# A change to a kernel

A Trainium2 kernel in Tile. Each change is traced through the code before it is run; then its result is given, and at the end why.

## The inputs

From the reference program:

~~~python
D_MODEL = 1024
BATCH = 1
SEQ = 512
DEPTH = 1
DEC_BATCH = 8
DEC_SEQ = 8
PAST_LEN = 1024
PAGE_SIZE = 128
ATTN_GROUPS = ((128, 1), (512, 4), (2048, 16))
N_GROUPS = 3
HEADS_PER_GROUP = 4
ATTN_HEAD_DIM = 128
N_ATTN_HEADS = N_GROUPS * HEADS_PER_GROUP
ATTN_QKV_W = N_ATTN_HEADS * ATTN_HEAD_DIM
ATTN_OUT_W = HEADS_PER_GROUP * ATTN_HEAD_DIM
BAND_BLOCK = 128
HG_EXPAND = 128
HG_HEADS = D_MODEL // HG_EXPAND
HG_DK = HG_EXPAND
HG_DV = D_MODEL // HG_HEADS
HG_W = HG_HEADS * HG_DK
HG_CHUNK = 64
D_FF = 4 * D_MODEL
SPLITS = [ATTN_QKV_W, 2 * ATTN_QKV_W, 3 * ATTN_QKV_W,
          3 * ATTN_QKV_W + HG_W, 3 * ATTN_QKV_W + 2 * HG_W, 3 * ATTN_QKV_W + 3 * HG_W,
          3 * ATTN_QKV_W + 4 * HG_W, 3 * ATTN_QKV_W + 4 * HG_W + D_MODEL]
N_IN = 3 * ATTN_QKV_W + 4 * HG_W + 2 * D_MODEL
DN_ALPHA = (2 * DEPTH) ** 0.25
DN_BETA = (8 * DEPTH) ** -0.25
LN_EPS = 1e-5
RMS_EPS = 1e-6
kernel_name = "hybrid_dilated_attn_hgrn2_decoder_step"
F32 = jnp.float32
~~~

## The kernel

This version passes the check below. Parts that the changes do not touch are left out, as marked.

~~~python
import math
from collections import deque
from contextlib import ExitStack
import numpy as np
import concourse.bass as bass
import concourse.tile as tile
from concourse import mybir
from concourse._compat import with_exitstack
F32 = mybir.dt.float32
F32R = mybir.dt.float32r
U8 = mybir.dt.uint8
AF = mybir.ActivationFunctionType
OP = mybir.AluOpType
AX = mybir.AxisListType
D = 1024
KT = D // 128
NP = 512
NB = 8
NTK = 8
NS = NB * NTK
NT = NP + NS
HF = NT // 2
NH = 4
DIL = (1, 4, 16)
CACHE = (128, 512, 1024)
NEG = -1.0e30
ALPHA = 2.0 ** 0.25
LN_EPS = 1e-5
RMS_EPS = 1e-6
QSCALE = 128.0 ** -0.5
SLOPES = (2.0 ** (-8.0 * np.arange(1, 13, dtype=np.float32) / 12)).astype(np.float32).reshape(3, 4)
C_ID, C_M0, C_M1, C_M2, C_SBC, C_SBN, C_BM, C_END = 0, 128, 384, 512, 640, 1024, 1384, 1392
LEVELS = (0, 1, 2, 4, 8, 16, 32, 64)
ROWS = {"b_ada": 0, "b_up": 48, "ln1_g": 80, "ln1_b": 88, "b_down": 96, "lb_param": 104, "hg_norm_w": 120}
def shape_constants():
# ... lines 36 to 43 left out
    for g in range(3):
        for p in range(128):
# ... lines 46 to 61 left out
            for t2 in range(NTK):
                d = t - t2
                if d >= 0 and d % DIL[g] == 0:
                    row[56 + t2] = -sl * np.float32(d)
            c[p, C_SBN + g * 120:C_SBN + (g + 1) * 120] = row
    for p in range(NS):
        c[p, C_BM + p // NTK] = 1.0
    m = np.zeros((128, 8, 128), np.float32)
    for n, h in enumerate(LEVELS):
        if h == 0:
            m[:, n] = i == j
# ... lines 73 to 75 left out
class Side:
    def __init__(self, lanes):
        self.lanes = {n: deque() for n in lanes}
        self.ready = {n: 0.0 for n in lanes}
        self.turn = deque(lanes)
        self.now = 0.0
        self.credit = 0.0
    def add(self, lane, gen):
        self.lanes[lane].append(gen)
    def busy(self, lanes=None):
        return any(self.lanes[n] for n in (lanes or self.lanes))
    def run(self, n):
        try:
            c, d = next(self.lanes[n][0])
        except StopIteration:
            self.lanes[n].popleft()
            return
        self.now += c
        self.credit -= c
        self.ready[n] = self.now + d
    def pump(self, main, rho):
        self.now += main
        self.credit = min(self.credit + main * rho, 2500.0)
        for _ in range(len(self.turn)):
            n = self.turn[0]
            self.turn.rotate(-1)
            if self.credit > 0 and self.lanes[n] and self.ready[n] <= self.now:
                self.run(n)
    def drain(self, lanes=None, until=None):
        names = [n for n in self.turn if lanes is None or n in lanes]
        while any(self.lanes[n] for n in names) and not (until and until()):
            n = min((n for n in names if self.lanes[n]), key=lambda n: self.ready[n])
            self.now = max(self.now, self.ready[n])
            self.run(n)
@with_exitstack
def decoder_step(ctx, tc, I, O):
    nc = tc.nc
    consts = ctx.enter_context(tc.tile_pool(name="consts", bufs=1))
    pages = ctx.enter_context(tc.tile_pool(name="pages", bufs=76))
    small = ctx.enter_context(tc.tile_pool(name="small", bufs=2))
    dram = ctx.enter_context(tc.tile_pool(name="dram", bufs=1, space=bass.MemoryType.DRAM))
    psum = ctx.enter_context(tc.tile_pool(name="psum", bufs=2, space=bass.MemoryType.PSUM))
    ctx.enter_context(tc.manual_schedule())
    V, A, G, PE, SP = nc.vector, nc.scalar, nc.gpsimd, nc.tensor, nc.sync
    side = Side(("p", "s0", "s1", "r"))
    def page(shape, name, dtype=F32):
        return pages.tile(shape, dtype, name=name, tag="page")
    def bank(shape, tag, bufs=2):
        return psum.tile(shape, F32, name=tag, tag=tag, bufs=bufs)
    def tiny(shape, name, bufs=2):
        return small.tile(shape, F32, name=name, tag=name, bufs=bufs)
    V_ADA, V_BUP, V_L1G, V_L1B, V_BD, V_HN = (ROWS[n] for n in ("b_ada", "b_up", "ln1_g", "ln1_b", "b_down", "hg_norm_w"))
    ctile = consts.tile([72, 128], F32, name="ctile")
    SP.dma_start(ctile, I["c_rows"])
    cst = consts.tile([128, C_END], F32, name="cst")
    SP.dma_start(cst, I["cst"])
    ident = cst[:, C_ID:C_ID + 128]
    vecs = consts.tile([128, 128], F32, name="vecs")
    SP.dma_start(vecs, I["rows"])
    xtm = []
    for b in range(5):
        rows = 128 if b < 4 else NS
        ps_ = []
        for e in range(2):
            t = page([128, 512], "xtm")
            src = I["x_prompt"][0, b * 128:(b + 1) * 128] if b < 4 else I["x_sample"].rearrange("b t d -> (b t) d")
            SP.dma_start(t[:rows], src[:, e * 512:(e + 1) * 512])
            ps_.append(t)
        xtm.append(ps_)
    lm = consts.tile([128, 8, 128], U8, name="lm")
    ones_s = consts.tile([128, 32], F32, name="ones_s")
    G.memset(ones_s, 1.0 / D)
    comb = consts.tile([128, 128], F32, name="comb")
    G.memset(comb, 1.0 / 32)
    epsl = consts.tile([128, 1], F32, name="epsl")
    G.memset(epsl, LN_EPS)
    epsr = consts.tile([128, 1], F32, name="epsr")
    G.memset(epsr, RMS_EPS)
    units = []
    def unit(src, row0, nk, col0, W, blocks):
        units.append(dict(src=src, row0=row0, nk=nk, col0=col0, W=W, blocks=blocks, pages=None))
    load_q = deque()
    live_pages = [0]
    NW = [32]
    def load_more():
        while load_q:
            u, k0 = load_q[0]
            if live_pages[0] + 1 > NW[0]:
                return
            load_q.popleft()
            kk = 512 // u["W"]
            t = page([128, kk, u["W"]], "wraw")
            r0 = u["row0"] + k0 * 128
            SP.dma_start(t, u["src"][r0:r0 + kk * 128, u["col0"]:u["col0"] + u["W"]].rearrange("(k p) n -> p k n", p=128))
            u.setdefault("pg", {})
            for q in range(kk):
                u["pg"][k0 + q] = t[:, q, :]
            live_pages[0] += 1
    def split(u, j):
        if u.get("plain"):
            return
        nk = u["nk"]
        load_more()
        u.setdefault("w", {})
        hi = [page([128, 4, 128], "whi", F32R) for _ in range(nk // 4)]
        lo = [page([128, 4, 128], "wlo", F32R) for _ in range(nk // 4)]
        kk = 512 // u["W"]
        for k in range(0, nk, kk):
            if kk == 1:
                srcs = [(u["pg"][k][:, j * 128:(j + 1) * 128], hi[k // 4][:, k % 4], lo[k // 4][:, k % 4])]
            else:
                srcs = [(u["pg"][k + q][:, j * 128:(j + 1) * 128], hi[k // 4][:, (k + q) % 4], lo[k // 4][:, (k + q) % 4])
                        for q in range(kk)]
            for s, a, b in srcs:
                A.activation(a, s, AF.Copy)
                V.tensor_sub(b, s, a)
        u["w"][j] = (hi, lo)
        if j == len(u["blocks"]) - 1:
            live_pages[0] -= nk * u["W"] // 512
            load_more()
    rho = [0.65]
    def mm_part(w, nk, xs, h, ps, ks):
        hi, lo = w
        seq = [(hi, 0), (hi, 1), (lo, 0)]
        n = 0
        for k in ks:
            for m, (ww, xi) in enumerate(seq):
                PE.matmul(ps, ww[k // 4][:, k % 4], xs[xi][k][:, h * HF:(h + 1) * HF],
                          start=(k == 0 and m == 0), stop=(k == nk - 1 and m == 2))
                n += 1
                if n % 8 == 0 and n < 3 * len(ks):
                    side.pump(8 * 123.0, rho[0])
    def mm_half(w, nk, xs, h, ps):
        mm_part(w, nk, xs, h, ps, range(nk))
    def run_block(u, j):
        blk = u["blocks"][j]
        for h in range(2):
            ps = bank([128, HF], "lin")
            mm_half(u["w"][j], u["nk"], blk["x"], h, ps)
            blk["evac"](h, ps)
            side.pump(8 * 123.0, rho[0])
        u["w"].pop(j)
        if blk.get("after"):
            blk["after"]()
    def hv(t, h):
        return t[:, h * HF:(h + 1) * HF]
    cT = consts.tile([128, KT, 32], F32, name="cT")
    G.memset(cT, 0.0)
    csg = consts.tile([72, 128], F32, name="csg")
    A.activation(csg, ctile, AF.Sigmoid)
# ... lines 226 to 228 left out
    PE.transpose(pv[:, 0:128], vecs, ident)
    V.tensor_copy(cT[:, :, 0:9], pv[:, 128:200].rearrange("p (k n) -> p k n", n=9))
    vT = consts.tile([128, 128], F32, name="vT")
    V.tensor_copy(vT, pv[:, 0:128])
    def vcol(off, k):
        return vT[:, off + k:off + k + 1]
    lbt = consts.tile([128, 4, 8], F32, name="lbt")
    lb0, lb1 = (vT[:, ROWS["lb_param"] + 8 * e:ROWS["lb_param"] + 8 * e + 8] for e in range(2))
    V.tensor_max(lbt[:, 0], lb0, lb1)
    V.tensor_sub(lbt[:, 1], lb0, lbt[:, 0])
    V.tensor_sub(lbt[:, 2], lb1, lbt[:, 0])
    A.activation(lbt[:, 1:3], lbt[:, 1:3], AF.Exp)
    V.tensor_add(lbt[:, 3], lbt[:, 1], lbt[:, 2])
    V.reciprocal(lbt[:, 3], lbt[:, 3])
    V.tensor_mul(lbt[:, 0], lbt[:, 1], lbt[:, 3])
    V.tensor_scalar(lbt[:, 1], lbt[:, 0], -1.0, 1.0, op0=OP.mult, op1=OP.add)
    mod = consts.tile([128, 48, 9], F32, name="mod")
    def ada_unit(s):
        u = dict(src=I["w_ada"][0], row0=0, nk=8, col0=s * 512, W=512, blocks=[None], plain=True, s=s)
        units.append(u)
    def run_ada(u):
        s = u["s"]
        load_more()
        pa = bank([128, 512], "tr")
        for k in range(KT):
            q = k % 4
            PE.matmul(pa[32 * q:32 * q + 32], cT[:, k], u["pg"][k], start=(k < 4), stop=(k >= 4), skip_group_check=True)
        live_pages[0] -= 8
        load_more()
        ma = page([128, 512], "moda")
        A.activation(ma, pa, AF.Copy)
        pm = bank([128, 4, 128], "tr")
        for jj in range(4):
            PE.transpose(pm[:, jj], ma[:, jj * 128:(jj + 1) * 128], ident)
        c0 = s * 4
        mt = tiny([128, 4, 9], "mt")
        m = mod[:, c0:c0 + 4]
        V.tensor_copy(mt, pm[:, :, 0:9])
        for q in range(1, 4):
            V.tensor_add(mt, mt, pm[:, :, 32 * q:32 * q + 9])
        V.tensor_add(m, mt, vT[:, c0:c0 + 4, None].to_broadcast([128, 4, 9]))
        if s in (2, 3, 8, 9):
            V.tensor_scalar(m, m, 1.0, None, op0=OP.add)
    def mcol(part, k):
        return mod[:, part * 8 + k, 0:1]
    def msam(part, k):
        return mod[:, part * 8 + k, 1:9][:, :, None].to_broadcast([128, NB, NTK])
    def sm(ap):
        return ap.rearrange("p (b t) -> p b t", t=NTK)
    w_in = I["w_in"][0]
    QKV = 1536
# ... lines 280 to 284 left out
    Hg_hi, Hg_lo = [None] * 8, [None] * 8
    Mg_hi, Mg_lo = [None] * 8, [None] * 8
    qs = [consts.tile([128, NH, NS], F32, name=f"qs{g}") for g in range(2)]
    ks = [consts.tile([128, NH, NS], F32, name=f"ks{g}") for g in range(2)]
    vs = [consts.tile([128, NH, NS], F32, name=f"vs{g}") for g in range(2)]
    vns = [None, None]
    Qf = [consts.tile([128, NH, 32], F32, name=f"Qf{i}") for i in range(2)]
# ... lines 292 to 294 left out
    stat_p = consts.tile([128, 3, 4, 2, NH], F32, name="stat_p")
    stat_s = consts.tile([128, 3, 2, NB], F32, name="stat_s")
    G.memset(stat_s, 0.0)
    osc = [dram.tile([NH, NP, 128], F32, name=f"osc{g}") for g in range(2)]
    ssc = [dram.tile([NP, 8], F32, name=f"ssc{g}") for g in range(2)]
    xsc = dram.tile([KT, 128, NT], F32, name="xsc")
    ssam = dram.tile([3, NB, 128, 128], F32, name="ssam")
# ... lines 302 to 309 left out
    def toks(t, g, c):
        return t[:, c * 128:(c + 1) * 128] if g == 0 else t[:, c:NP:4]
    def tokens_out(g, kv, tm, h):
        dst = out_p[g][0, 0, :, kv, h, :]
        if g == 0:
            G.dma_start(dst, tm[:, 3])
        else:
            G.dma_start(dst.rearrange("(i r) d -> i r d", r=4), tm)
    def prompt_att(g, h):
        q, k, v = qt.pop((g, h)), kt_.pop((g, h)), vt.pop((g, h))
        sl = float(SLOPES[g, h])
        Mx = cst[:, cmask[g]:cmask[g] + (256 if g == 0 else 128)]
# ... lines 322 to 324 left out
        vtm = page([128, 4, 128], "vtm")
        A.activation(vtm, vp, AF.Copy)
        yield 436, 0
        kp = bank([128, 4, 128], "tr")
# ... lines 329 to 341 left out
        if g == 0:
            P = [page([128, 2, 256], "P") for _ in range(2)]
            sp = bank([128, 2, 256], "att")
            PE.matmul(sp[:, 0, 128:256], q[:, 0:128], k[:, 0:128], start=True, stop=True)
            PE.matmul(sp[:, 1], q[:, 128:256], k[:, 0:256], start=True, stop=True)
            V.scalar_tensor_tensor(P[0][:, 0, 128:], Mx[:, 128:], sl, sp[:, 0, 128:], op0=OP.mult, op1=OP.add)
            V.scalar_tensor_tensor(P[0][:, 1], Mx, sl, sp[:, 1], op0=OP.mult, op1=OP.add)
            yield 640, 0
            sp = bank([128, 2, 256], "att")
            PE.matmul(sp[:, 0], q[:, 256:384], k[:, 128:384], start=True, stop=True)
            PE.matmul(sp[:, 1], q[:, 384:512], k[:, 256:512], start=True, stop=True)
            V.scalar_tensor_tensor(P[1], Mx[:, None, :].to_broadcast([128, 2, 256]), sl, sp, op0=OP.mult, op1=OP.add)
            V.tensor_reduce(nm[:, 0:1], P[0][:, 0, 128:], axis=AX.X, op=OP.max)
# ... lines 355 to 357 left out
        else:
            P = page([128, 4, 128], "P")
            sp = bank([128, 4, 128], "att")
            for c in range(4):
                PE.matmul(sp[:, c], toks(q, g, c), toks(k, g, c), start=True, stop=True)
            V.scalar_tensor_tensor(P, Mx[:, None, :].to_broadcast([128, 4, 128]), sl, sp, op0=OP.mult, op1=OP.add)
            V.tensor_reduce(nm, P, axis=AX.X, op=OP.max)
# ... lines 365 to 376 left out
        PT = []
        for a in range(0, len(pairs), 4):
            n = min(4, len(pairs) - a)
            tp = bank([128, 4, 128], "tr")
            for b in range(n):
                PE.transpose(tp[:, b], pairs[a + b][2], ident)
            t = page([128, 4, 128], "PT")
            A.activation(t[:, :n], tp[:, :n], AF.Copy)
            PT += [t[:, b] for b in range(n)]
            yield 109 * n, 800
        op = bank([128, 4, 128], "att")
        for n, (c, kc, _) in enumerate(pairs):
            first = n == 0 or pairs[n - 1][0] != c
            last = n == len(pairs) - 1 or pairs[n + 1][0] != c
            PE.matmul(op[:, c], PT[n], vtm[:, kc], start=first, stop=last)
        ot = page([128, 4, 128], "Op")
        V.tensor_copy(ot, op)
        yield 218 * len(pairs), 0
        if g == 0:
            O0[h] = ot
# ... lines 397 to 402 left out
        if att_done[0] == 12:
            side.add("p", prompt_merge())
    def merge_weights(st, n):
        w = tiny([128, 3, n], f"mw{n}")
        t = tiny([128, 2, n], f"mt{n}")
        M, L = t[:, 0], t[:, 1]
        V.tensor_tensor(M, st[:, 0, 0], st[:, 1, 0], op=OP.min)
        V.tensor_tensor(M, M, st[:, 2, 0], op=OP.min)
        for g in range(3):
            V.tensor_sub(w[:, g], M, st[:, g, 0])
# ... lines 413 to 421 left out
    def prompt_merge():
# ... lines 423 to 426 left out
        for g in (1, 2):
            sg = tiny([128, 4, 8], "sgl")
            SP.dma_start(sg, ssc[g - 1].rearrange("(c i) x -> i c x", i=128))
            sgs.append(sg)
        def load(h):
            og = [O0[h]]
            for g in (1, 2):
                t = page([128, 4, 128], "og")
                SP.dma_start(t, osc[g - 1][h].rearrange("(c i) d -> i c d", i=128))
                og.append(t)
            return og
# ... lines 438 to 460 left out
    def attn_page(h):
        if attn[h] is None:
            attn[h] = page([128, NT], "attn")
        return attn[h]
    def kv_load(g, b, r):
        src, dst = cache_in[g][0, b], out_s[g][0, b]
        tiles = page([128, 512], "kvK"), page([128, 512], "kvV")
# ... lines 468 to 481 left out
    def new_out(g):
        base = CACHE[g] - (8 if g < 2 else 0)
        vns[g % 2] = page([NS, NH * 128], "vns")
        for x, (src, dst) in enumerate(((ks[g % 2], page([NS, NH * 128], "kns")), (vs[g % 2], vns[g % 2]))):
            tp = bank([64, NH, 128], "tr")
            for h in range(NH):
                PE.transpose(tp[:, h], src[:, h], ident)
            V.tensor_copy(dst, tp.rearrange("p h d -> p (h d)"))
            G.dma_start(out_s[g][0, :, base:base + 8, x].rearrange("b t h d -> b t (h d)"), dst)
    def sample_att(g, lane):
# ... lines 492 to 494 left out
        loaded = {}
        def load():
            if todo:
                b, r = todo.popleft()
                loaded[b, r] = kv_load(g, b, r)
# ... lines 500 to 504 left out
        for _ in range(ahead_n):
# ... lines 506 to 508 left out
        qf, qm, pm = Qf[lane], Qm[lane], Pm[lane]
        def spread(dst, src):
            if g == 0:
                V.tensor_copy(dst[:, :, 0, 0:8], src)
                return
            step = 33 if g == 1 else 34
            for u in range(2):
                off = 4 * u if g == 1 else u
                V.tensor_copy(dst.rearrange("p h r t -> p h (r t)")[:, :, off:off + 3 * step + 1:step],
                              src[:, :, 4 * u:4 * u + 4] if g == 1 else src[:, :, u:8:2])
# ... lines 519 to 598 left out
    def q_block(g, h):
        t = page([128, NT], "qT")
        qt[g, h] = t
        if g == 0 and h == 0:
            side.drain(("s0", "s1"), lambda: sam_done[0] >= 2)
        def evac(hf, ps):
            A.activation(hv(t, hf), ps, AF.Copy, scale=QSCALE)
            if hf:
                V.tensor_copy(qs[g % 2][:, h], t[:, NP:NT])
        return dict(x=u_x, evac=evac)
    def lazy(maker):
        st = {}
        def evac(hf, ps):
            if not hf:
                st["b"] = maker()
            st["b"]["evac"](hf, ps)
        def after():
            if st["b"].get("after"):
                st["b"]["after"]()
        return dict(x=u_x, evac=evac, after=after)
    def k_block(g, h):
        t = page([128, NT], "kT")
        kt_[g, h] = t
        def evac(hf, ps):
            V.tensor_copy(hv(t, hf), ps)
            if hf:
                V.tensor_copy(ks[g % 2][:, h], t[:, NP:NT])
        return dict(evac=evac)
# ... lines 627 to 629 left out
        def evac(hf, ps):
            A.activation(hv(t, hf), ps, AF.Copy)
            if hf:
                V.tensor_copy(vs[g % 2][:, h], t[:, NP:NT])
        def after():
            side.add("p", prompt_att(g, h))
            if h == NH - 1:
                side.add("s0", sample_att(g, 0))
                side.add("s1", sample_att(g, 1))
        return dict(evac=evac, after=after)
    def bind(f, *a):
        return lazy(lambda: f(*a))
# ... lines 642 to 654 left out
    Asam = [consts.tile([64, 64], F32, name=f"Asam{i}") for i in range(2)]
    qrm = [consts.tile([128, NB, 32], F32, name=f"qrm{i}") for i in range(2)]
    for t in Asam + qrm:
        G.memset(t, 0.0)
    msq = consts.tile([128, 8, 5], F32, name="msq")
    G.memset(msq, 1.0)
    rstd = consts.tile([128, 8, 5], F32, name="rstd")
    oraw = {}
    hg_done = [0]
    def hq_block(h):
        t = page([128, NT], "hq")
        sg = page([128, NT], "sig")
        hq[h] = t
        def evac(hf, ps):
            A.activation(hv(sg, hf), ps, AF.Sigmoid)
            V.tensor_mul(hv(t, hf), ps, hv(sg, hf))
        return dict(evac=evac)
    def hf_block(h):
        t = page([128, NT], "hf")
        k = page([128, NT], "hk")
        hf_[h], hk[h] = t, k
        def evac(hf, ps):
            A.activation(hv(t, hf), ps, AF.Sigmoid)
            if hf:
                V.tensor_scalar(t, t, lbt[:, 1, h:h + 1], lbt[:, 0, h:h + 1], op0=OP.mult, op1=OP.add)
                V.tensor_scalar(k, t, -1.0, 1.0, op0=OP.mult, op1=OP.add)
        return dict(evac=evac)
    def hi_block(h):
        t = page([128, NT], "hv")
        hvv[h] = t
        def evac(hf, ps):
            A.activation(hv(t, hf), ps, AF.Copy)
        def after():
            side.add("p", hgrn(h))
        return dict(evac=evac, after=after)
    def ho_block(h):
        t = page([128, NT], "hso")
        sg = page([128, NT], "sig")
        hso[h] = t
        def evac(hf, ps):
            A.activation(hv(sg, hf), ps, AF.Sigmoid)
            V.tensor_mul(hv(t, hf), ps, hv(sg, hf))
        return dict(evac=evac)
    def s0_load(h):
        t = [page([128, 4, 128], "S0") for _ in range(2)]
        for e in range(2):
            SP.dma_start(t[e], I["state_hgrn"][0, 4 * e:4 * e + 4, h].rearrange("b k v -> k b v"))
        return t
    S0n = {}
    def hgrn(h):
# ... lines 705 to 713 left out
        T = page([128, NT], "T")
# ... lines 715 to 730 left out
        vsm = tiny([64, 128], "vsm")
        A.activation(vsm, vp, AF.Copy)
        yield 545, 0
        vm = [page([64, 4, 128], "vm") for _ in range(2)]
        for e in range(2):
            G.tensor_mul(vm[e], vsm[:, None, :].to_broadcast([64, 4, 128]),
                         cst[0:64, C_BM + 4 * e:C_BM + 4 * e + 4, None].to_broadcast([64, 4, 128]))
        for n, lv in enumerate(LEVELS):
            qq = q if lv == 0 else qr
            ap_ = bank([128, 4, 128], "att")
            for c in range(4):
                PE.matmul(ap_[:, c], k[:, c * 128:(c + 1) * 128], qq[:, c * 128:(c + 1) * 128], start=True, stop=True)
            cost = 872
            if lv <= 4:
                sA = bank([64, 64], "tr")
                PE.matmul(sA, k[:, NP:NT], qq[:, NP:NT], start=True, stop=True)
                cost += 213
            if lv:
# ... lines 749 to 763 left out
        ktm = page([128, 4, 128], "hktm")
        A.activation(ktm, kp, AF.Copy)
        kp = bank([64, 128], "tr")
        PE.transpose(kp, k[:, NP:NT], ident)
        ksm = tiny([64, 128], "ksm")
        A.activation(ksm, kp, AF.Copy)
        yield 545, 900
        for e in range(2):
# ... lines 772 to 774 left out
        for c in range(4):
            PE.matmul(sp[:, c], ktm[:, c], vtm[:, c], start=True, stop=True)
        S = page([128, 4, 128], "S")
        V.tensor_copy(S[:, 0], sp[:, 0])
# ... lines 779 to 783 left out
        for c in range(4):
            PE.matmul(op[:, c], a[:, c], vtm[:, c], start=True, stop=(c == 0))
            if c:
                PE.matmul(op[:, c], qr[:, c * 128:(c + 1) * 128], S[:, c - 1], start=False, stop=True)
        ot = page([128, 4, 128], "Oh")
        V.tensor_copy(ot, op)
# ... lines 790 to 793 left out
        os_ = bank([64, 128], "tr")
        PE.matmul(os_, asm, vsm, start=True, stop=False, skip_group_check=True)
        for b in range(NB):
            e = b // 4
            PE.matmul(os_[32 * e:32 * e + 32], qz[:, b], S0[e][:, b % 4], start=False, stop=(b % 4 == 3), skip_group_check=True)
        ots = tiny([64, 128], "Ohs", 4)
        V.tensor_copy(ots, os_)
# ... lines 801 to 803 left out
        for e in range(2):
            np_ = bank([128, 4, 128], "att")
            PE.matmul(np_, ksm, vm[e].rearrange("p b v -> p (b v)"), start=True, stop=True)
            t8 = Tl[8][:, 64 + 4 * e:64 + 4 * e + 4]
            G.tensor_mul(S0[e], S0[e], t8[:, :, None].to_broadcast([128, 4, 128]))
# ... lines 809 to 814 left out
        if hg_done[0] % 2 == 0:
            side.add("r", hgrn_out(h - 1, h))
    def hgrn_out(h0, h1):
        n = h1 - h0 + 1
# ... lines 819 to 821 left out
        for h in range(h0, h1 + 1):
            ot, ots = oraw.pop(h)
            so = hso.pop(h)
            G.tensor_mul(ot, ot, rstd[:, h, 0:4, None].to_broadcast([128, 4, 128]))
            G.tensor_scalar(ots, ots, rstd[0:64, h, 4:5], None, op0=OP.mult)
# ... lines 827 to 844 left out
    GA, GB = 8704, 9728
    sga, sgb, mra = {}, {}, {}
    def gate_block(n, d, nm):
        t = page([128, NT], nm)
        d[n] = t
        def evac(hf, ps):
            A.activation(hv(t, hf), ps, AF.Sigmoid)
        return dict(evac=evac)
    def exact_parts(src, hi, lo, k, nm):
        hi[k] = page([128, NT], nm + "h", F32R)
        lo[k] = page([128, NT], nm + "l", F32R)
        A.activation(hi[k], src, AF.Copy)
        V.tensor_sub(lo[k], src, hi[k])
    def ba_block(n):
        t = sga[n]
        def evac(hf, ps):
            V.tensor_mul(hv(t, hf), ps, hv(t, hf))
        return dict(evac=evac)
    def bb_block(n):
        ta, tb = sga.pop(n), sgb.pop(n)
        def evac(hf, ps):
            V.tensor_mul(hv(tb, hf), ps, hv(tb, hf))
            G.tensor_add(hv(tb, hf), hv(tb, hf), hv(ta, hf))
            if hf:
                exact_parts(tb, Mg_hi, Mg_lo, n, "mg")
        return dict(evac=evac)
    def before_branches():
        side.drain()
        for h in range(NH):
            exact_parts(attn[h], At_hi, At_lo, h, "at")
        for h in range(8):
            exact_parts(hgF[h], Hg_hi, Hg_lo, h, "hg")
    first = True
    for n0 in (0, 4):
        unit(w_in, 0, 8, GA + n0 * 128, 512, [bind(gate_block, n0 + i, sga, "ga") for i in range(4)])
# ... lines 880 to 888 left out
        for x in bl:
            x["x"] = (Hg_hi, Hg_lo)
        unit(I["w_branch_b"][0], 0, 8, n0 * 128, 512, bl)
    n_front = len(units)
    for n0 in (0, 4):
        unit(I["w_out"][0], 0, 8, n0 * 128, 512, [None] * 4)
    for qd in range(4):
        for n0 in (0, 4):
            unit(I["w_up"][0], 0, 8, (qd * 8 + n0) * 128, 512, [None] * 4)
        for n0 in (0, 4):
            unit(I["w_down"][0], qd * 1024, 8, n0 * 128, 512, [None] * 4)
    for u in units:
        for k0 in range(0, u["nk"], 512 // u["W"]):
            load_q.append((u, k0))
    load_more()
    xT = []
    def x_transposed(k0):
        xsp = bank([128, 4, NS], "ss")
        for k in range(k0, k0 + 4):
            PE.transpose(xsp[:, k - k0], xtm[4][k // 4][0:64, (k % 4) * 128:(k % 4 + 1) * 128], ident[0:64, 0:64])
        for k in range(k0, k0 + 4):
            xp = bank([128, 4, 128], "tr")
            for b in range(4):
                PE.transpose(xp[:, b], xtm[b][k // 4][:, (k % 4) * 128:(k % 4 + 1) * 128], ident)
            t = page([128, NT], "xT")
            xT.append(t)
            A.activation(t[:, 0:NP], xp.rearrange("p a b -> p (a b)"), AF.Copy)
            V.tensor_copy(t[:, NP:NT], xsp[:, k - k0])
    def affine(dst, src, part_sc, part_sh, k, half=None):
        lo_, hi_ = (0, NT) if half is None else (half * HF, (half + 1) * HF)
        e = min(hi_, NP)
        V.tensor_scalar(dst[:, lo_:e], src[:, lo_:e], mcol(part_sc, k), mcol(part_sh, k), op0=OP.mult, op1=OP.add)
        if hi_ > NP:
            V.tensor_mul(sm(dst[:, NP:NT]), sm(src[:, NP:NT]), msam(part_sc, k))
            V.tensor_add(sm(dst[:, NP:NT]), sm(dst[:, NP:NT]), msam(part_sh, k))
    flat = [(u, j) for u in units[:n_front] for j in range(len(u["blocks"]))]
    n_run = 0
    done_split = set()
    def ahead(i):
        while i < len(flat):
            u, j = flat[i]
            if u.get("plain"):
                i += 1
                load_more()
                if i < len(flat) and len(flat[i][0].get("pg", {})) < flat[i][0]["nk"]:
                    return
                continue
            if (id(u), j) not in done_split:
                done_split.add((id(u), j))
                split(u, j)
            return
    def make_u(k0):
        for k in range(k0, k0 + 4):
            t = page([128, NT], "u32")
            affine(t, xT[k], 1, 0, k)
            exact_parts(t, U_hi, U_lo, k, "u")
    run_ada(units[0])
    run_ada(units[1])
    x_transposed(0)
    make_u(0)
    x_transposed(4)
    u0 = units[2]
    early = {}
    for j in range(2):
        done_split.add((id(u0), j))
        split(u0, j)
        for h in range(2):
            early[j, h] = bank([128, HF], "lin" if j == 0 else "att")
            mm_part(u0["w"][j], 8, u_x, h, early[j, h], range(4))
    run_ada(units[3])
    run_ada(units[4])
    make_u(4)
    NW[0] = 12
    ahead(6)
    for j in range(2):
        for h in range(2):
            mm_part(u0["w"][j], 8, u_x, h, early[j, h], range(4, 8))
            u0["blocks"][j]["evac"](h, early[j, h])
        u0["w"].pop(j)
    for k in range(KT):
        SP.dma_start(xsc[k], xT[k])
    for i, (u, j) in enumerate(flat):
        if i < 6:
            continue
        if u.get("plain"):
            run_ada(u)
            continue
        ahead(i)
        ahead(i + 1)
        blk = u["blocks"][j]
        if blk.get("before"):
            blk["before"]()
        run_block(u, j)
        n_run += 1
        if n_run == 4:
            for e in range(2):
                t = page([128, 4, 128], "lmf")
                SP.dma_start(t, I["lmask"][:, 4 * e:4 * e + 4])
                G.tensor_copy(lm[:, 4 * e:4 * e + 4], t)
    side.drain()
    def blocks_of(us):
        return [(u, j) for u in us for j in range(4)]
    def split_once(u, j):
        if j not in u.setdefault("split", set()):
            u["split"].add(j)
            split(u, j)
    def halves_apart(blocks, xs, evac, between=None):
        split_once(*blocks[0])
        for h in range(2):
            for n, (u, j) in enumerate(blocks):
                if h == 0 and n + 1 < len(blocks):
                    split_once(*blocks[n + 1])
                ps = bank([128, HF], "lin")
                mm_half(u["w"][j], 8, xs, h, ps)
                evac(n, h, ps)
                if h:
                    u["w"].pop(j)
                side.pump(8 * 123.0, rho[0])
            if h == 0 and between:
                between()
    def gated(dst, ps, hf, part, k):
        d = hv(dst, hf)
        e = HF if hf == 0 else NP - HF
        V.scalar_tensor_tensor(d[:, 0:e], ps[:, 0:e], mcol(part, k), d[:, 0:e], op0=OP.mult, op1=OP.add)
        if hf:
            t = tiny([128, NS], "gs")
            V.tensor_mul(sm(t), sm(ps[:, e:HF]), msam(part, k))
            V.tensor_add(d[:, e:HF], d[:, e:HF], t)
    def ln1_gains():
        for k in range(KT):
            V.tensor_scalar(g2m[:, k], mod[:, 32 + k], vcol(V_L1G, k), None, op0=OP.mult)
            V.tensor_scalar(b2m[:, k], mod[:, 32 + k], vcol(V_L1B, k), None, op0=OP.mult)
        V.tensor_add(b2m, b2m, mod[:, 24:32])
    def layer_norm_1(h):
        def total(src):
            pa = bank([128, HF], "ss")
            for k in range(KT):
                q = k % 4
                PE.matmul(pa[32 * q:32 * q + 32], ones_s, src(k), start=(k < 4), stop=(k >= 4),
                          skip_group_check=True)
            t = page([128, HF], "lns")
            A.activation(t, pa, AF.Copy)
            return t
        def spread_sum(t):
            pb = bank([128, HF], "ss")
            PE.matmul(pb, comb, t, start=True, stop=True)
            return pb
        t = total(lambda k: hv(hT[k], h))
        yield 1200, 900
        pb = spread_sum(t)
        sq = [page([128, 2, HF], "sq") for _ in range(4)]
        for k in range(KT):
            V.tensor_sub(hv(hT[k], h), hv(hT[k], h), pb)
            A.activation(sq[k // 2][:, k % 2], hv(hT[k], h), AF.Square)
        yield 500, 4000
        t = total(lambda k: sq[k // 2][:, k % 2])
        yield 1200, 900
        pb = spread_sum(t)
        rs = page([128, HF], "lnr")
        A.activation(rs, pb, AF.Sqrt, bias=epsl)
        V.reciprocal(rs, rs)
        yield 500, 0
        e = HF if h == 0 else NP - HF
        us = {}
        for i in range(KT + 2):
            if i < KT:
                V.tensor_mul(hv(hT[i], h), hv(hT[i], h), rs)
            k = i - 1
            if 0 <= k < KT:
                t = hv(hT[k], h)
                u = us[k] = page([128, HF], "u2t")
                V.tensor_scalar(u[:, 0:e], t[:, 0:e], g2m[:, k, 0:1], b2m[:, k, 0:1], op0=OP.mult, op1=OP.add)
                if h:
                    V.tensor_mul(sm(u[:, e:HF]), sm(t[:, e:HF]), g2m[:, k, 1:9, None].to_broadcast([128, NB, NTK]))
                    V.tensor_add(sm(u[:, e:HF]), sm(u[:, e:HF]), b2m[:, k, 1:9, None].to_broadcast([128, NB, NTK]))
                else:
                    U2_hi[k] = page([128, NT], "u2h", F32R)
                    U2_lo[k] = page([128, NT], "u2l", F32R)
                A.activation(hv(U2_hi[k], h), u, AF.Copy)
                A.activation(t, t, AF.Identity, scale=vcol(V_L1G, k), bias=vcol(V_L1B, k))
            k = i - 2
            if 0 <= k:
                V.tensor_sub(hv(U2_lo[k], h), us.pop(k), hv(U2_hi[k], h))
            yield 0, 0
    wo = units[n_front:n_front + 2]
    mlp = units[n_front + 2:]
    rho[0] = 0.6
    hT = []
    g2m = consts.tile([128, KT, 9], F32, name="g2m")
    b2m = consts.tile([128, KT, 9], F32, name="b2m")
    ln1_gains()
    for k in range(KT):
        t = page([128, NT], "hT")
        SP.dma_start(t, xsc[k])
        A.activation(t, t, AF.Copy, scale=ALPHA)
        hT.append(t)
    U2_hi, U2_lo = [None] * 8, [None] * 8
    halves_apart(blocks_of(wo), (Mg_hi, Mg_lo), lambda n, h, ps: gated(hT[n], ps, h, 2, n),
                 lambda: side.add("p", layer_norm_1(0)))
    side.drain()
    side.add("p", layer_norm_1(1))
    acc = [None] * 8
    Hd = [[None] * 8, [None] * 8]
    def up_evac(qd, n):
        def evac(hf, ps):
            if Hd[0][n] is None or not hf:
                Hd[0][n] = page([128, NT], "hdh", F32R)
                Hd[1][n] = page([128, NT], "hdl", F32R)
            t = page([128, HF], "rel")
            A.activation(t, ps, AF.Relu, bias=vcol(V_BUP, qd * 8 + n))
            G.tensor_mul(t, t, t)
            A.activation(hv(Hd[0][n], hf), t, AF.Copy)
            V.tensor_sub(hv(Hd[1][n], hf), t, hv(Hd[0][n], hf))
        return evac
    def half(u, j, xs, h, evac):
        ps = bank([128, HF], "lin")
        mm_half(u["w"][j], 8, xs, h, ps)
        evac(h, ps)
        side.pump(8 * 123.0, rho[0])
    U2 = (U2_hi, U2_lo)
    up0 = [up_evac(0, n) for n in range(4)]
    halves_apart(blocks_of(mlp[0:1]), U2, lambda n, h, ps: up0[n](h, ps), side.drain)
    def down_evac(qd, n):
        def evac(hf, ps):
            if qd == 0:
                if not hf:
                    acc[n] = page([128, NT], "acc")
                A.activation(hv(acc[n], hf), ps, AF.Identity, bias=vcol(V_BD, n))
                A.activation(hv(hT[n], hf), hv(hT[n], hf), AF.Copy, scale=ALPHA)
            else:
                V.tensor_add(hv(acc[n], hf), ps, hv(acc[n], hf))
                if qd == 2:
                    gated(hT[n], hv(acc[n], hf), hf, 5, n)
        return evac
    seq = []
    for qd in range(4):
        for n in range(8):
            if qd == 0 and n < 4:
                continue
            seq.append((mlp[qd * 4 + n // 4], n % 4, U2, up_evac(qd, n)))
        if qd < 3:
            for n in range(8):
                seq.append((mlp[qd * 4 + 2 + n // 4], n % 4, (Hd[0], Hd[1]), down_evac(qd, n)))
    direct = deque((b, x) for b in range(NB) for x in range(4))
    def copy_rows():
        if direct:
            b, x = direct.popleft()
            o = out_s[2][0, b, 0:1024].rearrange("(m s) x h d -> m s (x h d)", s=16)
            i = cache_in[2][0, b].rearrange("(m s) x h d -> m s (x h d)", s=16)
            G.dma_start(o[16 * x:16 * x + 16, 8:16], i[16 * x:16 * x + 16, 8:16])
    split(*seq[0][:2])
    for i, (u, j, xs, ev) in enumerate(seq):
        if i + 1 < len(seq):
            split(*seq[i + 1][:2])
        if i >= 8:
            copy_rows()
        for h in range(2):
            half(u, j, xs, h, ev)
        u["w"].pop(j)
    TT = 96
    lgb = [[page([128, 512], "lgb") for _ in range(2)] for _ in range(2)]
    for x, nm in enumerate(("ln2_g", "ln2_b")):
        for e in range(2):
            SP.dma_start(lgb[x][e][0:TT], bass.AP(tensor=I[nm].tensor, offset=I[nm].offset + 512 * e, ap=[[0, TT], [1, 512]]))
    ysam = O[1].rearrange("b t d -> (b t) d")
    Y = {}
    st2 = {}
    def last_evac(n, h, ps):
        gated(hT[n], ps, h, 5, n)
        if n == 0:
            Y[h] = [[page([128, 512], "Y") for _ in range(2)] for _ in range(3)]
            st2[h] = tiny([TT, 3, 8, 6], "st2")
        side.add("p" if h == 0 else "s0", tokens_major(n, h))
    def tokens_major(n, h):
        tp = bank([TT, 3, 128], "tr")
        for q in range(3):
            PE.transpose(tp[:, q], hT[n][:, h * HF + q * TT:h * HF + (q + 1) * TT], ident)
        for q in range(3):
            y = Y[h][q][n // 4][0:TT, (n % 4) * 128:(n % 4 + 1) * 128]
            if q == 1:
                V.tensor_copy(y, tp[:, q])
            else:
                A.activation(y, tp[:, q], AF.Copy)
        for q in range(3):
            V.bn_stats(st2[h][:, q, n], Y[h][q][n // 4][0:TT, (n % 4) * 128:(n % 4 + 1) * 128])
        yield 330, 0
        if n == 7:
            mv = tiny([TT, 3, 2], "mv")
            rs = tiny([TT, 2, 3], "rs")
            for q in range(3):
                V.bn_aggr(mv[:, q], st2[h][:, q])
            A.activation(rs[:, 0], mv[:, :, 1], AF.Sqrt, bias=epsl[0:TT])
            V.reciprocal(rs[:, 0], rs[:, 0])
            V.scalar_tensor_tensor(rs[:, 1], mv[:, :, 0], -1.0, rs[:, 0], op0=OP.mult, op1=OP.mult)
            yield 0, 0
            for q in range(3):
                for e in range(2):
                    y = Y[h][q][e][0:TT]
                    A.activation(y, y, AF.Identity, scale=rs[:, 0, q:q + 1], bias=rs[:, 1, q:q + 1])
                    V.tensor_mul(y, y, lgb[0][e][0:TT])
                    (V if e else G).tensor_add(y, y, lgb[1][e][0:TT])
                    t0 = h * HF + q * TT
                    n0 = max(0, min(TT, NP - t0))
                    if n0:
                        SP.dma_start(O[0][0, t0:t0 + n0, e * 512:(e + 1) * 512], y[0:n0])
                    if n0 < TT:
                        SP.dma_start(ysam[:, e * 512:(e + 1) * 512], y[n0:TT])
                yield 0, 0
    halves_apart(blocks_of(mlp[14:16]), (Hd[0], Hd[1]), last_evac)
    side.drain()
_INS = ["x_prompt", "x_sample", "c_prompt", "c_sample", "cache_kv_w128", "cache_kv_w512", "cache_kv_w2048",
        "state_hgrn", "w_ada", "b_ada", "w_in", "lb_param", "hg_norm_w", "w_branch_a", "w_branch_b", "w_out",
        "ln1_g", "ln1_b", "w_up", "b_up", "w_down", "b_down", "ln2_g", "ln2_b"]
_OUTS = [(1, 512, 1024), (8, 8, 1024), (1, 1, 128, 2, 4, 128), (1, 1, 512, 2, 4, 128), (1, 1, 512, 2, 4, 128),
         (1, 1, 8, 128, 128), (1, 8, 128, 2, 4, 128), (1, 8, 512, 2, 4, 128), (1, 8, 1032, 2, 4, 128),
         (1, 8, 8, 128, 128)]
def laid_out(inputs):
    a = {n: np.ascontiguousarray(inputs[n]) for n in _INS if n not in ROWS and not n.startswith("c_")}
    rows = [np.asarray(inputs[n]).reshape(-1, 128) for n in ROWS]
    rows.append(np.zeros((128 - sum(len(r) for r in rows), 128), np.float32))
    a["rows"] = np.concatenate(rows)
    c = np.concatenate([np.asarray(inputs["c_prompt"]), np.asarray(inputs["c_sample"])])
    a["c_rows"] = np.ascontiguousarray(c.reshape(9, KT, 128).transpose(1, 0, 2)).reshape(72, 128)
    a["cst"], a["lmask"] = shape_constants()
    return a
def kernel(**inputs):
    import concourse.bacc as _bacc
    from concourse.bass_utils import run_bass_kernel_spmd as _run
    nc = _bacc.Bacc("TRN2", target_bir_lowering=False, num_devices=1)
    arrays = laid_out(inputs)
    ins = {n: nc.dram_tensor(f"in_{n}_dram", a.shape, mybir.dt.from_np(a.dtype), kind="ExternalInput").ap()
           for n, a in arrays.items()}
    outs = [nc.dram_tensor(f"out_{i}_dram", s, F32, kind="ExternalOutput").ap() for i, s in enumerate(_OUTS)]
    with tile.TileContext(nc) as tc:
        decoder_step(tc, ins, outs)
    res = _run(nc, [{f"in_{n}_dram": a for n, a in arrays.items()}], core_ids=[0])
    return tuple(res.results[0][f"out_{i}_dram"] for i in range(len(_OUTS)))
~~~

## The check

Each version is built for the chip and then run in the instruction-level simulator with its race detector on. The run must end, and the outputs must be finite and agree with the reference within bounds. A version can fail by a data race, a semaphore race, a deadlock, NaN or inf, wrong values, a read of memory that it has not written, or a refusal by the build. The simulator fills memory that was never written with NaN and refuses most reads of bytes that still belong to an earlier tile. Tile gives a tile its slot at its first write; tiles of one tag take their slots in the order in which the code first writes them, while other ready work may be reordered; a deadlock over slots is found when the kernel is built. The race detector takes semaphore waits and drains, with what follows from them, as order. Queue order serves between TensorE's matmuls and transposes, except in the row-tile case below; on another engine it does not order a compute instruction's write after an earlier compute instruction's read, whatever the distance. It also counts as data races, when nothing orders them, two engines on one PSUM bank and 32-partition quadrant, reads included; two matmuls from different row tiles of one tiling mode into one bank and quadrant; and two Pool instructions in which different Q7 cores both read or both write the same 16 partitions, the cores being counted from each operand's start partition. A wait on an engine's compute instruction covers its earlier compute instructions. Most reads of SBUF or PSUM bytes last written under another tensor's name are refused, padding included.

## Change 1, to the kernel above

~~~diff
--- before.py
+++ after.py
@@ -111,7 +111,8 @@
 def decoder_step(ctx, tc, I, O):
     nc = tc.nc
     consts = ctx.enter_context(tc.tile_pool(name="consts", bufs=1))
-    pages = ctx.enter_context(tc.tile_pool(name="pages", bufs=76))
+    pages = ctx.enter_context(tc.tile_pool(name="pages", bufs=60))
+    raw = ctx.enter_context(tc.tile_pool(name="raw", bufs=4))
     small = ctx.enter_context(tc.tile_pool(name="small", bufs=2))
     dram = ctx.enter_context(tc.tile_pool(name="dram", bufs=1, space=bass.MemoryType.DRAM))
     psum = ctx.enter_context(tc.tile_pool(name="psum", bufs=2, space=bass.MemoryType.PSUM))
@@ -153,46 +154,40 @@
     G.memset(epsr, RMS_EPS)
     units = []
     def unit(src, row0, nk, col0, W, blocks):
-        units.append(dict(src=src, row0=row0, nk=nk, col0=col0, W=W, blocks=blocks, pages=None))
+        units.append(dict(src=src, row0=row0, nk=nk, col0=col0, W=W, blocks=blocks, slots=[], w={}))
     load_q = deque()
-    live_pages = [0]
-    NW = [32]
+    live = [0]
+    NRAW = 4
     def load_more():
-        while load_q:
-            u, k0 = load_q[0]
-            if live_pages[0] + 1 > NW[0]:
-                return
-            load_q.popleft()
-            kk = 512 // u["W"]
-            t = page([128, kk, u["W"]], "wraw")
+        while load_q and live[0] < NRAW:
+            u, k0 = load_q.popleft()
+            W = u["W"]
+            kk = min(2048 // W, u["nk"] - k0)
+            t = raw.tile([128, kk, W], F32, name="wraw", tag="wraw")
             r0 = u["row0"] + k0 * 128
-            SP.dma_start(t, u["src"][r0:r0 + kk * 128, u["col0"]:u["col0"] + u["W"]].rearrange("(k p) n -> p k n", p=128))
-            u.setdefault("pg", {})
-            for q in range(kk):
-                u["pg"][k0 + q] = t[:, q, :]
-            live_pages[0] += 1
+            SP.dma_start(t, u["src"][r0:r0 + kk * 128, u["col0"]:u["col0"] + W].rearrange("(k p) n -> p k n", p=128))
+            u["slots"].append((k0, kk, t))
+            live[0] += 1
+    def loaded(u):
+        return sum(kk for _, kk, _ in u["slots"]) == u["nk"]
+    def weights_done(u):
+        live[0] -= len(u["slots"])
+        load_more()
     def split(u, j):
-        if u.get("plain"):
-            return
         nk = u["nk"]
         load_more()
-        u.setdefault("w", {})
+        assert loaded(u)
         hi = [page([128, 4, 128], "whi", F32R) for _ in range(nk // 4)]
         lo = [page([128, 4, 128], "wlo", F32R) for _ in range(nk // 4)]
-        kk = 512 // u["W"]
-        for k in range(0, nk, kk):
-            if kk == 1:
-                srcs = [(u["pg"][k][:, j * 128:(j + 1) * 128], hi[k // 4][:, k % 4], lo[k // 4][:, k % 4])]
-            else:
-                srcs = [(u["pg"][k + q][:, j * 128:(j + 1) * 128], hi[k // 4][:, (k + q) % 4], lo[k // 4][:, (k + q) % 4])
-                        for q in range(kk)]
-            for s, a, b in srcs:
-                A.activation(a, s, AF.Copy)
-                V.tensor_sub(b, s, a)
+        for k0, kk, t in u["slots"]:
+            for k in range(0, kk, 4):
+                src = t[:, k:k + 4, j * 128:(j + 1) * 128]
+                a, b = hi[(k0 + k) // 4], lo[(k0 + k) // 4]
+                A.activation(a, src, AF.Copy)
+                V.tensor_sub(b, src, a)
         u["w"][j] = (hi, lo)
         if j == len(u["blocks"]) - 1:
-            live_pages[0] -= nk * u["W"] // 512
-            load_more()
+            weights_done(u)
     rho = [0.65]
     def mm_part(w, nk, xs, h, ps, ks):
         hi, lo = w
@@ -244,17 +239,18 @@
     V.tensor_scalar(lbt[:, 1], lbt[:, 0], -1.0, 1.0, op0=OP.mult, op1=OP.add)
     mod = consts.tile([128, 48, 9], F32, name="mod")
     def ada_unit(s):
-        u = dict(src=I["w_ada"][0], row0=0, nk=8, col0=s * 512, W=512, blocks=[None], plain=True, s=s)
+        u = dict(src=I["w_ada"][0], row0=0, nk=8, col0=s * 512, W=512, blocks=[None], slots=[], w={}, plain=True, s=s)
         units.append(u)
     def run_ada(u):
         s = u["s"]
         load_more()
+        assert loaded(u)
+        wk = {k0 + k: t[:, k] for k0, kk, t in u["slots"] for k in range(kk)}
         pa = bank([128, 512], "tr")
         for k in range(KT):
             q = k % 4
-            PE.matmul(pa[32 * q:32 * q + 32], cT[:, k], u["pg"][k], start=(k < 4), stop=(k >= 4), skip_group_check=True)
-        live_pages[0] -= 8
-        load_more()
+            PE.matmul(pa[32 * q:32 * q + 32], cT[:, k], wk[k], start=(k < 4), stop=(k >= 4), skip_group_check=True)
+        weights_done(u)
         ma = page([128, 512], "moda")
         A.activation(ma, pa, AF.Copy)
         pm = bank([128, 4, 128], "tr")
@@ -898,7 +894,7 @@
         for n0 in (0, 4):
             unit(I["w_down"][0], qd * 1024, 8, n0 * 128, 512, [None] * 4)
     for u in units:
-        for k0 in range(0, u["nk"], 512 // u["W"]):
+        for k0 in range(0, u["nk"], 2048 // u["W"]):
             load_q.append((u, k0))
     load_more()
     xT = []
@@ -930,7 +926,7 @@
             if u.get("plain"):
                 i += 1
                 load_more()
-                if i < len(flat) and len(flat[i][0].get("pg", {})) < flat[i][0]["nk"]:
+                if i < len(flat) and not loaded(flat[i][0]):
                     return
                 continue
             if (id(u), j) not in done_split:
@@ -958,7 +954,6 @@
     run_ada(units[3])
     run_ada(units[4])
     make_u(4)
-    NW[0] = 12
     ahead(6)
     for j in range(2):
         for h in range(2):
~~~

### Trace

1. The diff, hunk by hunk.
   - Pools: `pages` goes from 76 to 60 slots, and a new pool `raw` has 4 slots with tag `wraw`.
   - `unit`: the dict gains `slots` and `w`.
   - `load_more`: it now loads a `[128, kk, W]` tile with `kk = min(2048 // W, nk - k0)`, and is bounded by `live[0] < NRAW`.
   - `loaded` and `weights_done` are new.
   - `split`: it reads `u["slots"]` and makes one activation and one subtract per four k tiles.
   - `ada_unit` and `run_ada`: the operand comes from `wk`.
   - Queue filling: the stride is `2048 // u["W"]`.
   - `ahead`: it tests `loaded`.
   - `NW[0] = 12` is removed.

2. Space. A `page` slot is sized by `[128, NT]`, which is 576 × 4 = 2304 bytes. Before, 76 × 2304 = 175104 bytes. Now 60 × 2304 = 138240, plus 4 × 2048 × 4 = 32768, makes 171008. That is 4096 bytes less than the passing code, so there is no space fault.

3. Does the load cover each unit exactly? For W=512 and nk=8, k0 is 0 and 4, kk is 4, giving two tiles of 8192 bytes. For W=256 there is one tile with kk=8, also 8192 bytes. For W=128 there is one entry, with kk = min(16, 8) = 8. W=384 would misalign the groups of four, but the old `live_pages[0] -= nk * u["W"] // 512` would subtract 6 against 8 loads, so such a width is not plausible. Some of the `unit` calls are left out. For the printed units, `k` in `range(0, kk, 4)` stays inside the tile.

4. Can `assert loaded(u)` fire at the start? The loop skips `i < 6`, while units 0, 1, 3 and 4 go through `run_ada` and unit 2 has its blocks 0 and 1 run, so unit 2 has two blocks (W=256, one tile).
   - The initial `load_more()` loads units 0 and 1, live = 4.
   - `run_ada(units[0])`: live 2, then unit 2's tile and unit 3's first, live 4.
   - `run_ada(units[1])`: live 2, then unit 3's second and unit 4's first, live 4.
   - `split(u0, 0)` finds its tile. `split(u0, 1)` calls `weights_done`, live 3, and unit 4's second tile is loaded.
   - `run_ada(units[3])` and `run_ada(units[4])` are both loaded.

5. And later? Units load in order and each takes at most two tiles. At the first split of a unit, earlier ordinary units have been given back. `ahead` passes over a plain unit only when `loaded(flat[i][0])` holds for the next one. A plain unit (2) and its successor (2) fit in 4. The assert holds.

6. Operands. `src = t[:, k:k + 4, j * 128:(j + 1) * 128]` is `[128, 4, 128]` with unit inner step, and so are `a` and `b` in shape. Both are SBUF, with the partition in dim 0. `a` is written by the ScalarE activation before the VectorE `tensor_sub` of the same group, under Tile's tracking. `wk[k]` is `[128, 512]` and written by the DMA. All bytes of `hi` and `lo` are covered, since k0 + k takes 0 and 4. Nothing is read unwritten.

7. The question left is whether 60 slots hold all pages that are not raw. The old code kept at most 12 raw pages in the steady state, leaving 64 for the others, and when the load queue ran dry nearly all 76 were free for them. The new pool gives 60 everywhere.

8. Middle check, `halves_apart(blocks_of(wo), ...)`. Each split takes 2 `whi` and 2 `wlo` pages. `u["w"].pop(j)` happens only `if h:`, because both halves use the weights. So at the end of h=0 there are 8 × 4 = 32 weight pages, 16 in `Mg_hi`/`Mg_lo`, and 8 in `hT`, 56 in all. In h=1 `layer_norm_1(0)` adds `lns`, four `sq` and more while blocks release 4 at a time. This is near 60, and the exact peak depends on the pump.

9. Last phase, `halves_apart(blocks_of(mlp[14:16]), (Hd[0], Hd[1]), last_evac)`. Pages live throughout its h=0 pass:
   - `Hd[0]` and `Hd[1]`: 8 + 8 = 16, read by every block's matmuls in both halves.
   - `hT`: 8, updated by `gated` in both halves.
   - `lgb`: 4, written by the DMAs before the pass and read only when `n == 7` in `tokens_major`.
   
   That is 28. `acc` ended at qd=2, and `U2` ended with the last up block.

10. Weights and Y on top. Before block n of h=0 the code splits block n+1. `last_evac(0, 0, ps)` creates `Y[0]` and queues `tokens_major`. Pumps come three times per block (after matmuls 8 and 16, and after the evacuation), each worth 984 × 0.6 = 590 credit against a cost of 330, and lane `p` has only these items. So `tokens_major(0, 0)` writes `Y[0][q][0]`, 3 pages, in the pump after block 0, and `tokens_major(4, 0)` writes `Y[0][q][1]`, 3 more, after block 4.
    - n=0: blocks 0 and 1 split, 8 weight pages, 28 + 8 = 36.
    - n=4: blocks 0 to 5 split, 24, plus Y 3: 55. Then Y 6: 58.
    - n=5: `split_once(*blocks[6])` asks for 4 more: 62.
    - n=6: block 7 asks for another 4: 66.

    In the old pool the peak was 66 plus the 8 raw pages of `mlp[15]`, 74 of 76, which agrees with that version passing.

11. Can any of the 58 be freed for block 6? The third page of that split needs one. Weight pages of blocks 0 to 5 are last read by h=1 matmuls. Those write later `lin` banks, and `lin` tiles are first written in code order, after the h=0 banks of blocks 6 and 7. The bank of block 6 cannot be completed without block 6's `whi`/`wlo`. `Hd` and `hT` wait for the same h=1 matmuls. `Y[0]` and `lgb` wait for `tokens_major(7, 0)`, which needs `hT[7]` after block 7's h=0. Every holder waits on an instruction behind the blocked split. The cycle closes and does not depend on timing: even with Y's second set delayed, block 7's split would bring 32 + 28 + 3 = 63.

12. The raw slots themselves. Four tiles are held by counter, and each new load follows the reads of the tiles it replaces in code order, so the new pool adds no cycle of its own. Races: Tile puts the waits on the new tiles, and no PSUM use changed.

13. Weighing. Loading, splitting and operand shapes hold. The certain fault is the slot count: the final `halves_apart` needs 66 `page` slots at once and the pool has 60. A tighter spot in the `wo` phase would give the same kind of failure earlier. The forecast is a deadlock over slots, found when the kernel is built.

Verdict before the run: it deadlocks (chance of passing: 4 in 100).

### Result

The version deadlocked.

~~~text
DeadlockException: Deadlock detected!
Tile whi_16116 (needed by I-16121, InstActivation from kernel.py::186) is waiting for a slot of tag 'page' of pool 'pages' (bufs=60); all of that tag's slots are held by Y_15922, Y_15923, Y_15924, Y_15925, Y_15926, Y_15927, hT_11278, hT_11281, hT_11284, hT_11287, hT_11290, hT_11293, hT_11296, hT_11299, hdh_15345, hdh_15415, hdh_15489, hdh_15559, hdh_15629, hdh_15699, hdh_15773, hdh_15835, hdl_15346, hdl_15416, hdl_15490, hdl_15560, hdl_15630, hdl_15700, hdl_15774, hdl_15836, lgb_15872, lgb_15873, lgb_15874, lgb_15875, whi_15880, whi_15881, whi_15888, whi_15889, whi_15939, whi_15940, whi_15983, [cut]
If the tiles on a line above must be live at the same time, raise bufs= for their tag or give some of them another tag.
  line 1217, in kernel: with tile.TileContext(nc) as tc:
~~~

## Trying a fix

Steps 10 and 11 found this: whi_16116 is the third page of block 6's split. The list, cut after whi_15983, names six Y, eight hT, sixteen hdh/hdl and four lgb; 24 weight pages of blocks 0 to 5 and two of block 6 would make 60.

~~~diff
--- before.py
+++ after.py
@@ -1190,5 +1190,6 @@
                         SP.dma_start(ysam[:, e * 512:(e + 1) * 512], y[n0:TT])
                 yield 0, 0
-    halves_apart(blocks_of(mlp[14:16]), (Hd[0], Hd[1]), last_evac)
+    halves_apart(blocks_of(mlp[14:15]), (Hd[0], Hd[1]), last_evac)
+    halves_apart(blocks_of(mlp[15:16]), (Hd[0], Hd[1]), lambda n, h, ps: last_evac(n + 4, h, ps))
     side.drain()
 _INS = ["x_prompt", "x_sample", "c_prompt", "c_sample", "cache_kv_w128", "cache_kv_w512", "cache_kv_w2048",
~~~

One unit's weights take 16 pages. With 28 standing pages and at most 12 Y pages the peak is 56 of 60, with no added space. Both Y sets now overlap, but st2, mv and rs have two slots each, and each lane keeps n in order. The earlier phases got past slot allocation in the reported build and are unchanged. The remaining risk is a race or value fault in the new raw loading that the deadlock hid. Chance of passing: 87 in 100.

The patched version passed the check.

The patched version passed, which confirms that the final pass now fits in 60 `page` slots and that the raw loading agrees with the reference; it was not run on a chip. The patch cures the fault: at most 16 weight pages stay live across the halves. The 56 given before the run is a bound, not the peak: `Y[1][q][1]` is first written after block 4's second half, when that block's four weight pages have had their last read. The most live at once is 24 + 16 + 9 = 49, at block 7's split, since `hT[0]` to `hT[3]` have had their last access by then. It gives up part of an overlap: normalising the first half can run beside the second-half matmuls of four blocks, no longer eight.

## Why change 1 failed

The deciding rule is in the stated check: a tile takes its slot at its first write, in code order within a tag. A split whose pages find no slot therefore stops the build when every holder can be released only by instructions behind it. Before the change `bufs=76` covered this pass: 66 plus 8 raw pages is 74.

On a chip. The build stops while the instructions are being ordered, so no program exists and nothing reaches a chip.

The trace in hindsight. The forecast was right. Steps 9 to 11 decided it, and they hold. Step 8 left the peak of the `wo` phase open, and step 13 kept an earlier failure there possible; the result settles this, since the tile that waits is asked for while the last pass's Y pages are held, and the patched version passed with that phase unchanged. Steps 3 to 5 rested on left-out `unit` calls: W=256 for unit 2 and at most two tiles per unit are inferred. The asserts did not fire, but the widths stay unprinted.

To carry over. When a change cuts the slots of a shared tag, recount the live tiles in each phase up to the last one, above all where a loop keeps operands from a first pass for a second, and ask whether any holder can be released before the next first write.
